# A change to a kernel

A Trainium2 kernel in raw Bass. Each change is traced through the code before it is run; then its result is given, and at the end why.

## The inputs

From the reference program:

~~~python
D_MODEL = 1024
BATCH = 1
SEQ = 256
DEPTH = 2
DEC_BATCH = 8
DEC_SEQ = 4
PAST_LEN = 1024
PAGE_SIZE = 128
N_EVEN = (DEPTH + 1) // 2
N_ODD = DEPTH // 2
HD_A = 64
D_A = D_MODEL // 2
H_A = D_A // HD_A
MOBA_BLOCK = 256
MOBA_TOPK = 3
Q_CHUNK = 16
N_BUCKETS = 32
MAX_DISTANCE = 128
C_CONV = D_MODEL // 2
CONV_W = 31
D_IN_EVEN = 3 * D_A + 2 * C_CONV
D_MIX_EVEN = D_A + C_CONV
D_GM = D_MODEL
GM_CHUNK = 128
G_C = 8
CG = D_GM // G_C
N_MEM = 256
H_X = 4
HD_X = D_MODEL // H_X
N_EXPERTS = 16
N_GROUPS = 4
EPG = N_EXPERTS // N_GROUPS
TOP_K = 2
D_FF = 512
ALPHA = (2 * DEPTH) ** 0.25
BETA = (8 * DEPTH) ** -0.25
LN_EPS = 1e-5
kernel_name = 'hybrid_moba_conv_gmlp_moe_decoder_step'
~~~

The reference program's inputs, by name, type and shape:

~~~text
x_prompt: float32 [1, 256, 1024]
x_sample: float32 [8, 4, 1024]
cache_k: float32 [1, 80, 128, 8, 64]
cache_v: float32 [1, 80, 128, 8, 64]
state_conv: float32 [1, 8, 30, 512]
cache_mem_k: float32 [2, 8, 256, 4, 256]
cache_mem_v: float32 [2, 8, 256, 4, 256]
page_table: int32 [8, 8]
mem_prompt: float32 [1, 256, 1024]
rel_bias: float32 [32, 8]
w_in_even: float32 [1, 1024, 2560]
conv_w: float32 [1, 31, 512]
conv_b: float32 [1, 512]
conv_ln_g: float32 [1, 512]
conv_ln_b: float32 [1, 512]
w_out_even: float32 [1, 1024, 1024]
w_in_odd: float32 [1, 1024, 2048]
sgu_ln_g: float32 [1, 1024]
sgu_ln_b: float32 [1, 1024]
sgu_w: float32 [1, 8, 128, 128]
sgu_b: float32 [1, 8, 128]
w_out_odd: float32 [1, 1024, 1024]
w_xq: float32 [2, 1024, 1024]
w_xkv: float32 [2, 1024, 2048]
w_xo: float32 [2, 1024, 1024]
w_router: float32 [1024, 16]
router_bias: float32 [16]
w_exp_gate: float32 [2, 16, 1024, 512]
w_exp_up: float32 [2, 16, 1024, 512]
w_exp_down: float32 [2, 16, 512, 1024]
ln_g: float32 [2, 3, 1024]
ln_b: float32 [2, 3, 1024]
~~~

## The kernel

This version passes the check below. Parts that the changes do not touch are left out, as marked.

~~~python
from contextlib import ExitStack
import numpy as np
import concourse.bass as bass
from concourse import mybir
ALU = mybir.AluOpType
ACT = mybir.ActivationFunctionType
X = mybir.AxisListType.X
F32 = mybir.dt.float32
I32 = mybir.dt.int32
BF16 = mybir.dt.bfloat16
P = 128
D = 1024
SEQ = 256
DB, DS = 8, 4
NTOK = SEQ + DB * DS
S0 = SEQ
DEPTH = 2
PAST, PAGE = 1024, 128
NPAGE = PAST // PAGE
# ... lines 20 to 24 left out
NE, NG, EPG, DFF = 16, 4, 4, 512
FT = D // P
ALPHA = (2 * DEPTH) ** 0.25
# ... lines 28 to 30 left out
SLOTS = 6
KSTEPS, XSTEPS = 16, 8
PROMPT_SCORES_AFTER, PROMPT_VALUES_AFTER, MEMORY_VALUES_AFTER = 1, 10, 5
# ... lines 34 to 41 stand in the diff
NXT = -(-NROW // P)
SETS = 3
NFURTHER = -(-NTOK // CAP) - 1
T_OH4, T_OHS = 0, 380
NTABLE = 380 + PAST + DB * DS
def bucket(n):
    n = np.maximum(n, 0)
    half = NB_BUCKET // 2
    nf = np.maximum(n, 1).astype(np.float32)
    large = half + (np.log(nf / np.float32(half)) / np.float32(np.log(MAXDIST / half))
                    * np.float32(NB_BUCKET - half)).astype(np.int32)
    return np.where(n < half, n, np.minimum(large, NB_BUCKET - 1))
def shape_constants():
    c = np.zeros((P, NCONST), np.float32)
    c[:, C_ID:C_ID + P] = np.eye(P)
    row = np.arange(P)
    b4, q = row // 32, row % 4
    for g in range(2):
        for b in range(DB):
            for j in range(DS):
                seen = (b == 4 * g + b4) & (j <= q)
                c[:, C_OWN + 32 * g + 4 * b + j] = np.where(seen, 0.0, NEG)
    c[:, C_IDX:C_IDX + 4] = np.arange(1, 5)
    c[:, C_FIRST:C_FIRST + 4] = np.arange(4, 0, -1)
    e = np.arange(4)
    c[:, C_TRI:C_TRI + 16] = (e[None, :] < e[:, None]).astype(np.float32).reshape(-1)
    c[:, C_BEFORE:C_BEFORE + P] = row[:, None] < row[None, :]
# ... lines 69 to 79 stand in the diff
        t[32 * j + bucket(n)[n >= 0], T_OH4 + np.arange(380)[n >= 0]] = 1
        k = np.arange(PAST)
        t[32 * j + bucket(PAST + j - k), T_OHS + k] = 1
        for b in range(DB):
            for i in range(j + 1):
                t[32 * j + bucket(np.array(j - i)), T_OHS + PAST + 4 * b + i] = 1
    return c, t
def unit_order():
    u = [("in_even", n) for n in (0, 1, 2, 4, 3)]
    u += [("K", g, c) for g in range(2) for c in range(4)]
    u += [("V", 0, c) for c in range(4)] + [("xkv", 0, 0)] + [("V", 1, c) for c in range(4)]
    u += [("xkv", 0, 1), ("xkv", 0, 2)]
    for l in range(DEPTH):
# ... lines 93 to 95 left out
        if l == 0:
            u += [("xkv", 0, 3)]
        u += [("xq", l, n) for n in range(2)]
        u += [("memK", l, g, h) for g in range(2) for h in range(2)]
# ... lines 100 to 109 stand in the diff
    def add(stage, n, owners):
        t.extend((stage, i, owners[i % len(owners)]) for i in range(n))
    def even():
        if len(t) % 2:
            t.append(("pad", len(t), "-"))
# ... lines 115 to 149 left out
    t.append(("mv0", 0, "s"))
    add("cvar", 1, "v")
    t.append(("mv0", 1, "s"))
    for l in range(DEPTH):
        if l:
# ... lines 155 to 160 stand in the diff
            add("vtok", 6, "vs")
# ... lines 162 to 169 stand in the diff
        add(f"xq{l}", 8, "vs")
        add(f"xs{l}", 4, "s")
        even()
        for n in range(4):
            t.append((f"xkt{l}", n, "SsVv"[n]))
        for i in range(XSTEPS):
            if i + 1 < XSTEPS:
                for n in range(4):
                    t.append((f"xkt{l}", 4 * (i + 1) + n, "SsVv"[n]))
            if i == MEMORY_VALUES_AFTER:
                for s, j in XPTPO:
                    t.append((f"{s}{l}", j, "vs"[j % 2]))
# ... lines 182 to 189 left out
        if l + 1 < DEPTH:
            add(f"memT{l + 1}", 8, "vs")
        add(f"var{3 * l + 1}", 1, "v")
        if l + 1 < DEPTH:
# ... lines 194 to 204 stand in the diff
        ("pt", 6), ("pt", 7), ("po", 2), ("po", 3)]
XPTPO = [("xpt", 0), ("xpt", 1), ("xpo", 0), ("xpt", 2), ("xpo", 1), ("xpt", 3), ("xpo", 2), ("xpo", 3)]
def build(nc, x_prompt, x_sample, cache_k, cache_v, state_conv, cache_mem_k, cache_mem_v, page_table,
# ... lines 208 to 212 left out
    units = unit_order()
    UIDX = {u: i for i, u in enumerate(units)}
# ... lines 215 to 223 left out
    with ExitStack() as ctx:
# ... lines 225 to 230 left out
        xT, zT, mixT, qT = (feats[:, FT * NTOK * i:FT * NTOK * (i + 1)].rearrange("p (f m) -> p f m", f=FT) for i in range(4))
        arena = sb("arena", [P, 17408])
        cst = sb("cst", [P, NCONST])
# ... lines 234 to 246 left out
        def view(off, *shape):
            n = int(np.prod(shape))
            v = arena[:, off:off + n]
            if len(shape) == 2:
                return v.rearrange("p (a b) -> p a b", b=shape[1])
            if len(shape) == 3:
                return v.rearrange("p (a b c) -> p a b c", b=shape[1], c=shape[2])
            return v
# ... lines 255 to 260 left out
        BIAS = view(4096, 8, 384)
# ... lines 262 to 274 left out
        PTP = view(16248, 2, 384)
# ... lines 276 to 291 left out
        PX = view(8192, 8, 256)
        XPT = view(10240, 2, 512)
# ... lines 294 to 297 left out
        YA, YB = view(0, 3, 1024), view(3072, 3, 1024)
        XTOK = view(8448, 3, 1024)
        POS = view(11520, 3, NE)
        COMB = view(11568, 3, NE)
        MASK = view(11616, 3, NE)
        PICK = view(11664, 3, NE)
        MORE = view(11712, NE)
        BASE = view(11728, NE)
        SCAN = view(11744, NE)
        ROW = view(11760, 2, 3)
        WT = view(11766, 2, 3)
# ... lines 309 to 316 stand in the diff
        ones = view(11904, P)
# ... lines 318 to 323 stand in the diff
        H = work[:, 768:1024]
        HT = work[:, 1024:1152].rearrange("p (j m) -> p j m", j=2)
        YS = work[:, 1152:1664]
        PT, EQA, EQB = (work[:, 1664 + 96 * i:1760 + 96 * i].rearrange("p (t m) -> p t m", m=CAP) for i in range(3))
        LEFT = work[:, 1952:1958].rearrange("p (a b) -> p a b", b=3)
        W4 = arena[0:DS, 10496:10528].rearrange("p (g t) -> p g t", g=8)
        W4R = arena[0:DS, 10528:10784].rearrange("p (g b t) -> p g b t", g=8, b=DB)
        GAMMA, BETA = view(12800, 1024), view(13824, 1024)
        vT = view(0, 8, NTOK)
        gvtok = view(2304, 3, 1024)
# ... lines 334 to 340 stand in the diff
        by_slot = dram("by_slot", NROW, D)
        unit_in = [sem(f"unit_in{i}") for i in range(SLOTS)]
# ... lines 343 to 382 left out
        mem_in = [sem(f"mem_in{l}") for l in range(DEPTH)]
# ... lines 384 to 391 left out
        steps_ready = sem("steps_ready")
# ... lines 393 to 404 left out
        class Chunks:
            def __init__(self, tag):
# ... lines 407 to 413 left out
                self.silu = sem(f"{tag}_silu")
# ... lines 415 to 446 left out
        def evacuated(eng, stage, i):
            eng.wait_ge(*emptied_by(TIDX[stage, i]))
# ... lines 449 to 453 left out
        def slot(u):
            return ring[:, u % SLOTS, :]
        def experts_in(j):
            return -(-(NE - j // 3) // SETS)
        LANDED, BEFORE = [], []
# ... lines 459 to 465 stand in the diff
        def place(l, p, j):
            u = UIDX["moe", l, 3 * p + j] if p < 2 else None
            return (slot(u), unit_in[u % SLOTS], BEFORE[u]) if p < 2 else (EXTRA[j], extra_in[j], 16 * experts_in(6) * l)
# ... lines 469 to 479 left out
        for l in range(DEPTH):
# ... lines 481 to 483 left out
            for n in range(2):
# ... lines 485 to 487 left out
                READER["xkv", l, n] = (f"mk{l}", 2 * n + 1)
                READER["xkv", l, 2 + n] = (f"mv{l}", 2 * n + 1)
        def slot_free(sp, u):
# ... lines 491 to 496 stand in the diff
            elif k[0] in ("V", "memV"):
                sp.wait_ge(values_used, 4 * k[1] + k[2] + 1 if k[0] == "V" else 8 + 4 * k[1] + 2 * k[2] + k[3] + 1)
            else:
                full(sp, *READER[k])
        block = ctx.enter_context(nc.Block())
        @block.sync
        def _(sp):
            sp.dma_start(xtok[:, 0:2, :], x_prompt[0].rearrange("(t p) d -> p t d", p=P)).then_inc(in_x, 16)
            sp.dma_start(xtok[0:32, 2, :], x_sample.rearrange("b s d -> (b s) d")).then_inc(in_x, 16)
            sp.dma_start(pages[:, :], page_table.rearrange("(a b) n -> a (b n)", a=1)).then_inc(in_pages, 16)
            def mat(w, n):
                return w[:, 512 * n:512 * n + 512].rearrange("(k p) n -> p k n", p=P)
            def load(u, dst8):
                kind = units[u]
                s = unit_in[u % SLOTS]
                if kind[0] in "KV":
                    cache = cache_k if kind[0] == "K" else cache_v
                    _, g, c = kind
                    for b4 in range(4):
                        for t in range(2):
                            at = (4 * g + b4) * NPAGE + 2 * c + t
                            page = sp.value_load(pages[0:1, at:at + 1], min_val=0, max_val=NPHYS - 1)
                            sp.dma_start(dst8[:, 2 * b4 + t, :],
                                         cache[0, bass.ds(page, 1)].rearrange("a t h d -> (a t) (h d)")).then_inc(s, 16)
                    return
                if kind[0] == "memK":
                    _, l, g, h = kind
                    d4 = slot(u).rearrange("p (b t n) -> p b t n", b=4, t=2)
                    for b4 in range(4):
                        rows = cache_mem_k[l, 4 * g + b4].rearrange("(t p) h d -> p t (h d)", p=P)
                        sp.dma_start(d4[:, b4], rows[:, :, 512 * h:512 * h + 512]).then_inc(s, 16)
                    return
                if kind[0] == "memV":
                    _, l, g, t = kind
                    d4 = slot(u).rearrange("p (b n) -> p b n", b=4)
                    for b4 in range(4):
                        rows = cache_mem_v[l, 4 * g + b4].rearrange("(t p) h d -> p t (h d)", p=P)
                        sp.dma_start(d4[:, b4], rows[:, t, :]).then_inc(s, 16)
# ... lines 535 to 539 left out
                else:
                    _, l, n = kind
                    src = mat({"out": (w_out_even, w_out_odd)[l][0], "xkv": w_xkv[l], "xq": w_xq[l],
                               "xo": w_xo[l]}[kind[0]], n)
# ... lines 544 to 549 stand in the diff
                    sp.wait_ge(kt_read, KSTEPS)
                    sp.dma_start(memtok[0], mem_prompt[0].rearrange("(t p) d -> p t d", p=P)).then_inc(mem_in[0], 16)
                if units[u][0] != "moe":
                    slot_free(sp, u)
                    load(u, slot(u).rearrange("p (k n) -> p k n", k=8))
                    u += 1
                    continue
                l = units[u][1]
                def expert(e, p, n):
                    for j in range(3):
                        where, landed, _ = place(l, p, j)
                        w = (w_exp_gate, w_exp_up, w_exp_down)[j]
                        sp.dma_start(where.rearrange("p (k n) -> p k n", k=(8, 8, 4)[j]),
                                     w[l, bass.ds(e, 1)].rearrange("a (k p) n -> p (a k) n", p=P)).then_inc(landed, 16)
                for p in range(2):
                    for j in range(3):
                        slot_free(sp, u + 3 * p + j)
                    expert(p, p, 0)
# ... lines 568 to 579 stand in the diff
            def mm(out, lhsT, rhs, first, last):
                return pe.matmul(out, lhsT, rhs, start=first, stop=last)
# ... lines 582 to 660 left out
            def turn_keys(i):
# ... lines 662 to 665 left out
                for b4 in range(4):
                    bank_free(pe, "kt", 4 * i + b4)
                    for f in range(2):
                        for t in range(2):
                            at = P * (2 * fp + f)
# ... lines 671 to 773 left out
            def memory_keys(l, tiles=range(4)):
                for i in range(8):
                    evacuated(pe, f"memT{l}", i)
                for i in tiles:
                    u = UIDX["xkv", l, i // 2]
                    W = slot(u).rearrange("p (k n) -> p k n", k=8)
                    arrived(pe, u)
                    bank_free(pe, f"mk{l}", i)
                    for c in range(2):
                        j = 2 * (i % 2) + c
                        for k in range(8):
                            last = mm(ACC(f"mk{l}", i)[:, 256 * c:256 * c + 256], W[:, k, P * j:P * j + P],
                                      memT[l][:, k, :], k == 0, k == 7)
                    last.then_inc(acc_full, 1)
            def memory_values(l, tiles=range(4)):
                for i in tiles:
                    n, t = i // 2, i % 2
                    u = UIDX["xkv", l, 2 + n]
                    W = slot(u).rearrange("p (k n) -> p k n", k=8)
                    arrived(pe, u)
                    bank_free(pe, f"mv{l}", i)
                    for k in range(8):
                        last = mm(ACC(f"mv{l}", i), memT[l][:, k, P * t:P * t + P], W[:, k, :], k == 0, k == 7)
                    last.then_inc(acc_full, 1)
            memory_turned(0)
            pe.wait_ge(ones_set, 2)
            memory_keys(0, (0, 1))
            sample_values(1)
            turn_rows(1)
            memory_keys(0, (2, 3))
            mean_tile("cmean", mixT[:, 4:8, :], ones_c, 4, lambda k:
                      pe.wait_ge(conv_step, 6 * (CW - 1) + 2 * k + 2) if k < 3 else pe.wait_ge(conv_pool, 2 * CW - 1))
            memory_values(0, (0,))
            mean_tile("cvar", zT, ones_c, 4, lambda k: pe.wait_ge(sq_c, 1))
            memory_values(0, (1,))
# ... lines 809 to 816 stand in the diff
                for n in range(2):
                    project(f"xq{l}", UIDX["xq", l, n], xT, 4 * n,
# ... lines 819 to 827 left out
                def turn_keys(i):
# ... lines 829 to 832 left out
                    for b4 in range(4):
                        bank_free(pe, f"xkt{l}", 4 * i + b4)
                        for f in range(2):
                            for t in range(2):
                                at = P * (2 * fp + f)
# ... lines 838 to 850 left out
                def values(g):
                    bank_free(pe, f"xspt{l}{g}", 0)
                    pe.wait_ge(probs, 3 + (DEPTH + 1) * l + 1 + g + 1)
# ... lines 854 to 872 left out
                def prompt_values():
                    pe.wait_ge(probs, 3 + (DEPTH + 1) * l + 1)
# ... lines 875 to 953 left out
            def experts(l):
                bank_free(pe, f"router{l}", 0)
                for t, r in enumerate(rows_of):
                    for k in range(8):
                        if t == 0:
                            pe.wait_ge(x_ready, xr(3 * l + 1) + k + 1)
                        last = mm(ACC(f"router{l}", 0)[0:r, NE * t:NE * t + NE], xT[:, k, P * t:P * t + r], wrt[:, k, :],
                                  k == 0, k == 7)
                last.then_inc(acc_full, 1)
                for i in range(6):
                    t, half = i // 2, i % 2
                    r = rows_of[t]
                    bank_free(pe, f"xtok{l}", i)
# ... lines 967 to 972 stand in the diff
                R = ACC(f"rank{l}", 0)
                for t in (3, 0, 1, 2):
                    for s_ in range(min(t + 1, 3)):
# ... lines 976 to 983 stand in the diff
                pick(S, 0)
                turn_picked(S, 0)
                def expert(e, p, n):
                    W = []
                    for j in range(3):
# ... lines 989 to 996 stand in the diff
                        pick(S, c + 1)
                        turn_h(S, c)
                        turn_picked(S, c + 1)
# ... lines 1000 to 1014 stand in the diff
                            if f == 0:
# ... lines 1016 to 1018 left out
            for l in range(DEPTH):
                if l:
                    for n in range(2):
                        project("u", UIDX["in_odd", n], xT, 4 * n, lambda k: evacuated(pe, f"xf{l - 1}", k))
# ... lines 1023 to 1028 stand in the diff
                        bank_free(pe, "wm", i)
                        for g in range(4):
                            last = pe.transpose(ACC("wm", i)[:, P * g:P * g + P], WLD[:, 4 * i + g, :], ident)
# ... lines 1032 to 1034 left out
                    for g in range(8):
                        last = mm(ACC("wbd", 0)[0:32, 32 * g:32 * g + 32], W4R[:, g].rearrange("p b t -> p (b t)"),
                                  cst[0:DS, C_REP:C_REP + 32], True, True)
# ... lines 1038 to 1084 left out
        def common(eng, who):
# ... lines 1086 to 1107 left out
            return dict(
# ... lines 1109 to 1122 left out
                mk=lambda l: evac(eng, who, f"mk{l}", 4, lambda i, a: copy(
                    mkT[l][:, 2 * i:2 * i + 2, :], a.rearrange("p (f m) -> p f m", f=2))),
                mv=lambda l: evac(eng, who, f"mv{l}", 4, lambda i, a: copy(
# ... lines 1126 to 1136 left out
        def sample_rows(eng, who, g):
# ... lines 1138 to 1140 left out
            for f in range(4):
                for r in range(2):
                    rr = slice(64 * r, 64 * r + 64)
                    h = 2 * f + r
                    ins = copy(mixT[rr, f, S0 + 16 * g:S0 + 16 * g + 16].rearrange("p (b q) -> p b q", b=4),
                               a[rr, f, :, 4 * h:4 * h + 4])
            ins.then_inc(emptied[who], 1)
        def ptpo(eng, who, table, l=None):
            copy = copier(eng, who)
            for s, i in table:
# ... lines 1151 to 1155 left out
                if s == "pt":
                    if i >= 2:
                        full(eng, "po", i // 2 - 1)
                    ins = copy(PTP[:, i % 2, :], a[:, 0:384])
                elif s == "po":
                    ins = copy(mixT[:, i, 0:SEQ], a[:, 0:SEQ])
                elif s == "xpt":
                    if i >= 2:
                        full(eng, f"xpo{l}", i - 2)
                    ins = copy(XPT[:, i % 2, :], a)
                else:
                    ins = copy(mixT[:, 2 * i:2 * i + 2, 0:SEQ], a.rearrange("p (f q) -> p f q", f=2))
                ins.then_inc(emptied[who], 1)
        @block.vector
        def _(dve):
            steps = [0]
            def link(ins):
                steps[0] += 1
                ins.then_inc(dve_step, 1)
                dve.wait_ge(dve_step, steps[0])
            taps = [(w, f, part) for w in range(CW) for f in range(3) for part in range(2)]
            def conv_taps(n):
                for _ in range(min(n, len(taps) - done[0])):
# ... lines 1179 to 1182 left out
                    if w:
                        dve.wait_ge(conv_step, done[0] - 5)
                        ins = dve.scalar_tensor_tensor(out=y, in0=u, scalar=tap, in1=y, op0=ALU.mult, op1=ALU.add)
                    else:
                        ins = dve.tensor_scalar(y, u, tap, cparT[:, f, 31:32], ALU.mult, ALU.add)
                    ins.then_inc(conv_step, 1)
# ... lines 1189 to 1233 left out
            for i in range(4):
                full(dve, "dbias", i)
                a = ACC("dbias", i).rearrange("p (m h) -> p h m", h=8)
                ins = dve.tensor_copy(BIAS[:, :, 128 + 64 * i:192 + 64 * i], a)
                if i >= 2:
                    ins = dve.tensor_copy(BIAS[:, :, 64 * i - 128:64 * i - 64], a)
                ins.then_inc(emptied["v"], 1)
# ... lines 1241 to 1253 left out
            def sample_softmax(g):
# ... lines 1255 to 1265 left out
                dve.tensor_scalar(nb, pen, sm, None, ALU.subtract).then_inc(negmax, 1)
# ... lines 1267 to 1289 left out
            dve.tensor_tensor(SALL[:, :, 128:384], SALL[:, :, 128:384],
                              st[:, 56:64].unsqueeze(2).to_broadcast([P, 8, 256]), ALU.mult).then_inc(probs, 1)
# ... lines 1292 to 1300 left out
            def center(stage, zz, n, done, step):
                full(dve, stage, 0)
                m = ACC(stage, 0)[:, 0:NTOK].unsqueeze(1).to_broadcast([P, step, NTOK])
                for c in range(0, n, step):
                    ins = dve.tensor_tensor(zz[:, c:c + step, :], zz[:, c:c + step, :], m, ALU.subtract)
                    ins.then_inc(done if c + step < n else emptied["v"], 1)
# ... lines 1307 to 1327 left out
            for l in range(DEPTH):
# ... lines 1329 to 1380 left out
                dve.tensor_tensor(PX, PX, st[:, 48:56].unsqueeze(2).to_broadcast([P, 8, 256]), ALU.mult).then_inc(probs, 1)
# ... lines 1382 to 1390 left out
                def mem_rows(g):
                    dve.wait_ge(values_used, 8 + 4 * l + 2 * g + 2)
                    dve.tensor_copy(XPV[:, 1, :], psN[:, :]).then_inc(xpv_ready, 1)
                    for half in range(2):
                        full(dve, f"xpvt{l}{g}", half)
                        a = ACC(f"xpvt{l}{g}", half).rearrange("p (f b c) -> p f b c", f=4, b=4)
                        for f in range(4):
                            h = 2 * half + f // 2
                            ins = dve.tensor_copy(mixT[:, 4 * half + f, S0 + 16 * g:S0 + 16 * g + 16].rearrange("p (b q) -> p b q", b=4),
                                                  a[:, f, :, 4 * h:4 * h + 4])
                        ins.then_inc(emptied["v"], 1)
# ... lines 1402 to 1417 left out
                dve.memset(ones, 1.0).then_inc(ones_ready, 1)
# ... lines 1419 to 1446 left out
                link(dve.tensor_reduce(mx, g3, X, ALU.max))
                link(dve.tensor_tensor(v3, g3, mx.unsqueeze(2).to_broadcast([P, 3, 4]), ALU.is_equal))
                link(dve.tensor_tensor(v3, v3, cst[:, C_FIRST:C_FIRST + 4].unsqueeze(1).to_broadcast([P, 3, 4]), ALU.mult))
                link(dve.tensor_reduce(mx, v3, X, ALU.max))
                link(dve.tensor_tensor(b3, v3, mx.unsqueeze(2).to_broadcast([P, 3, 4]), ALU.is_equal))
                link(dve.tensor_tensor(top.rearrange("p (g e) -> p g e", e=4), top.rearrange("p (g e) -> p g e", e=4),
                                       best.unsqueeze(2).to_broadcast([P, 12, 4]), ALU.mult))
                once = cst[:, C_ONCE:C_ONCE + 48].rearrange("p (t e) -> p t e", t=3)
                dve.tensor_tensor(MASK, top.rearrange("p (t e) -> p t e", t=3), once, ALU.mult).then_inc(comb_ready, 1)
                full(dve, f"rank{l}", 0)
                R = ACC(f"rank{l}", 0)
# ... lines 1458 to 1467 stand in the diff
                link(dve.tensor_tensor(POS, POS, MASK, ALU.mult))
                dve.tensor_reduce(ROW[:, 0, :], POS, X, ALU.max)
                link(dve.tensor_reduce(ROW[:, 1, :], POS, X, ALU.add))
                link(dve.tensor_tensor(ROW[:, 1, :], ROW[:, 1, :], ROW[:, 0, :], ALU.subtract))
                S = chunks[l]
                row = cst[:, C_ROW:C_ROW + CAP].unsqueeze(1).to_broadcast([P, 3, CAP])
# ... lines 1474 to 1476 left out
                def compare(c):
                    dve.tensor_tensor(EQA, LEFT[:, 0, :].unsqueeze(2).to_broadcast([P, 3, CAP]), row, ALU.is_equal)
                    dve.tensor_tensor(EQB, LEFT[:, 1, :].unsqueeze(2).to_broadcast([P, 3, CAP]), row, ALU.is_equal)                       .then_inc(S.compared, 1)
                    dve.wait_ge(S.compared, c + 1)
                    dve.tensor_tensor(PT, EQA, EQB, ALU.add)
# ... lines 1482 to 1490 stand in the diff
                dve.wait_ge(S.picked, 1)
# ... lines 1492 to 1494 left out
                link(dve.tensor_reduce(mx, tmp.rearrange("p (t e) -> p t e", t=3), X, ALU.add))
                link(dve.reciprocal(mx, mx))
                link(dve.tensor_tensor(COMB, tmp.rearrange("p (t e) -> p t e", t=3),
                                       mx.unsqueeze(2).to_broadcast([P, 3, NE]), ALU.mult))
                for pick in range(2):
                    link(dve.tensor_tensor(PICK, POS, ROW[:, pick, :].unsqueeze(2).to_broadcast([P, 3, NE]), ALU.is_equal))
                    link(dve.tensor_tensor(PICK, PICK, COMB, ALU.mult))
                    link(dve.tensor_reduce(WT[:, pick, :], PICK, X, ALU.add))
                def chunk(c):
                    dve.wait_ge(S.silu, c + 1)
# ... lines 1505 to 1511 left out
                dve.wait_ge(steps_ready, l + 1)
# ... lines 1513 to 1521 left out
                def z_rows(t):
# ... lines 1523 to 1528 left out
                    for half in range(2):
                        ins = dve.bn_stats(STATS[0:r, t, half, :], YA[0:r, t, 512 * half:512 * half + 512])
# ... lines 1531 to 1558 left out
        def _(act):
            cm = common(act, "s")
            act.dma_start(cst[:, :], const).then_inc(in_const, 16)
# ... lines 1562 to 1598 left out
            def memory_keys(l, tiles):
                for i in tiles:
                    full(act, f"mk{l}", i)
                    act.activation(mkT[l][:, 2 * i:2 * i + 2, :], ACC(f"mk{l}", i).rearrange("p (f m) -> p f m", f=2), ACT.Copy)\
                        .then_inc(emptied["s"], 1)
# ... lines 1604 to 1619 left out
            def memory_values(l, tiles):
                for i in tiles:
                    full(act, f"mv{l}", i)
                    act.activation(mvtok[l][:, i % 2, 512 * (i // 2):512 * (i // 2) + 512], ACC(f"mv{l}", i), ACT.Copy)\
                        .then_inc(emptied["s"], 1)
# ... lines 1625 to 1642 left out
            def finish(nth):
                root(std_ready, f"var{nth}")
                for f in range(8):
                    act.wait_ge(scaled, 8 * turn_of(nth) + f + 1)
                    act.activation(xT[:, f, :], zT[:, f, :], ACT.Identity, bias=parT[:, f, 6 + nth:7 + nth]).then_inc(x_ready, 1)
# ... lines 1648 to 1652 left out
            for l in range(DEPTH):
                if l:
# ... lines 1655 to 1660 left out
                    for c in range(4):
                        if c < 3:
                            act.wait_ge(cen_v, c + 1)
# ... lines 1664 to 1677 stand in the diff
                cm["xq"](l)
                nm = 3 + 6 * l
                for h in range(4):
                    act.wait_ge(negmax, nm + h + 1)
                    for t in range(2):
                        ins = act.activation(PX[:, 2 * h + t, :], ACC(f"xs{l}", h)[:, 256 * t:256 * t + 256], ACT.Exp,
                                             bias=st[:, 16 + 2 * h + t:17 + 2 * h + t],
                                             accum_out=st[:, 32 + 2 * h + t:33 + 2 * h + t])
                    ins.then_inc(emptied["s"], 1)
# ... lines 1687 to 1703 left out
                if l + 1 < DEPTH:
                    cm["memT"](l + 1)
                finish(3 * l + 1)
                if l + 1 < DEPTH:
                    memory_keys(l + 1, (0,))
                full(act, f"router{l}", 0)
                act.wait_ge(scores_set, l + 1)
                act.activation(RT[:, 48:80], ACC(f"router{l}", 0)[:, 0:32], ACT.Sigmoid)
                act.activation(RT[0:32, 80:96], ACC(f"router{l}", 0)[0:32, 32:48], ACT.Sigmoid)\
# ... lines 1713 to 1719 stand in the diff
                    act.activation(XR, psN[:, 0:256], ACT.Copy).then_inc(S.rows_out, 1)
                    act.wait_ge(S.rows_turned, c + 1)
                    act.activation(XS, psN[:, 0:256].rearrange("p (j m) -> p j m", j=2), ACT.Copy).then_inc(S.rows, 1)
# ... lines 1723 to 1746 stand in the diff
                        scale=parT[:, f, 3 * l + 2:3 * l + 3]))
        @block.gpsimd
        def _(pool):
# ... lines 1750 to 1759 left out
            pool.dma_start(rbias[:, :], router_bias.rearrange("(a e) -> a e", a=1).to_broadcast([P, NE])).then_inc(in_misc, 16)
# ... lines 1761 to 1798 left out
            for l in range(DEPTH):
# ... lines 1800 to 1816 left out
                if l + 1 == DEPTH:
                    pool.dma_start(GAMMA, ln_g[l, 2:3].to_broadcast([P, D])).then_inc(ln_rows, 16)
                    pool.dma_start(BETA, ln_b[l, 2:3].to_broadcast([P, D])).then_inc(ln_rows, 16)
                S = chunks[l]
                pool.wait_ge(slots_zero, 16 * NXT)
                pool.wait_ge(steps_ready, l + 1)
                last = pool.value_load(LASTI[0:1, 0:1], min_val=NE - 1, max_val=NCHUNK - 1)
                def store(rows, at):
                    for q in range(4):
                        pool.dma_start(by_slot[rows, 256 * q:256 * q + 256], YS[32 * q:32 * q + 32, at]).then_inc(S.stored, 16)
# ... lines 1827 to 1833 left out
                pool.tensor_tensor(SPARE, LASTF[0:1], LASTF[0:1], ALU.add).then_inc(all_stored, 1)
                pool.wait_ge(all_stored, l + 1)
                for t, r in enumerate(rows_of):
                    for pick, to in ((0, YA), (1, YB)):
                        pool.indirect_dma_start(to[0:r, t, :], None, by_slot,
                                                bass.IndirectOffsetOnAxis(IDX[0:r, pick, t:t + 1], 0)).then_inc(gathered[t], 16)
                if l == 0:
# ... lines 1841 to 1848 left out
                    pool.tensor_copy(W4R, W4.unsqueeze(2).to_broadcast([DS, 8, DB, DS])).then_inc(w_masked, 1)
# ... lines 1850 to 1864 left out
            pool.wait_ge(out_mem, 32 * DEPTH)
# ... lines 1866 to 1872 left out
def kernel(**inputs):
# ... lines 1874 to 1880 left out
    for name in _INS + list(consts):
        a = _np.ascontiguousarray(inputs[name] if name in inputs else consts[name])
        arrays[f"in_{name}"] = a
        args.append(nc.dram_tensor(f"in_{name}", a.shape, _mybir.dt.from_np(a.dtype), kind="ExternalInput").ap())
    for i, shape in enumerate(_OUTS):
        args.append(nc.dram_tensor(f"out_{i}", shape, _mybir.dt.float32, kind="ExternalOutput").ap())
# ... lines 1887 to 1889 left out
~~~

## The check

Each version is built for the chip and then run in the instruction-level simulator with its race detector on. The run must end, and the outputs must be finite and agree with the reference within bounds. A version can fail by a data race, a semaphore race, a deadlock, NaN or inf, wrong values, a read of memory that it has not written, or a refusal by the build. The simulator fills memory that was never written with NaN and refuses most reads of bytes that still belong to an earlier tile. The race detector takes semaphore waits and drains, with what follows from them, as order. Queue order serves between TensorE's matmuls and transposes, except in the row-tile case below; on another engine it does not order a compute instruction's write after an earlier compute instruction's read, whatever the distance. It also counts as data races, when nothing orders them, two engines on one PSUM bank and 32-partition quadrant, reads included; two matmuls from different row tiles of one tiling mode into one bank and quadrant; and two Pool instructions in which different Q7 cores both read or both write the same 16 partitions, the cores being counted from each operand's start partition. A wait on an engine's compute instruction covers its earlier compute instructions. Most reads of SBUF or PSUM bytes last written under another tensor's name are refused, padding included.

## Change 1, to the kernel above

~~~diff
--- before.py
+++ after.py
@@ -34,8 +34,8 @@
 UNIT = 8 * 512
 NACC = 4
 C_ID, C_OWN, C_IDX, C_FIRST, C_TRI = 0, 128, 192, 196, 200
-C_BEFORE, C_ONCE, C_LIMIT, C_PLACE, C_BLOCK, C_REP, C_ROW = 216, 344, 392, 400, 416, 448, 480
-NCONST = 512
+C_BEFORE, C_ONCE, C_LIMIT, C_PLACE, C_BLOCK, C_REP, C_ROW, C_FIXED = 216, 344, 392, 400, 416, 448, 480, 512
+NCONST = 528
 CAP = 32
 NCHUNK = NE + (2 * NTOK - NE) // CAP
 NROW = CAP * NCHUNK
@@ -69,11 +69,12 @@
     c[:, C_ONCE:C_ONCE + 48] = 1
     c[32:, C_ONCE + 32:C_ONCE + 48] = 0
     c[:, C_LIMIT:C_LIMIT + NFURTHER] = CAP * np.arange(1, NFURTHER + 1) + 0.5
-    c[:, C_PLACE:C_PLACE + NE] = CAP * np.arange(NE)
+    c[:, C_PLACE:C_PLACE + NE] = np.arange(NE)
     r = np.arange(32)
     c[:32, C_BLOCK:C_BLOCK + 32] = (r[:, None] // 4 == r[None, :] // 4) & (r[:, None] <= r[None, :])
     c[:4, C_REP:C_REP + 32] = np.tile(np.eye(4), 8)
     c[:, C_ROW:C_ROW + CAP] = np.arange(CAP)
+    c[:, C_FIXED:C_FIXED + SETS] = 1000 * np.arange(SETS, 0, -1)
     t = np.zeros((P, NTABLE), np.float32)
     for j in range(4):
         n = np.arange(380) - 252 + 128 - j
@@ -100,10 +101,10 @@
         u += [("memV", l, g, t) for g in range(2) for t in range(2)]
         u += [("xo", l, n) for n in range(2)]
         if l + 1 < DEPTH:
-            u += [("xkv", l + 1, n) for n in range(2)]
+            u += [("xkv", l + 1, 0)]
         u += [("moe", l, n) for n in range(SLOTS)]
         if l + 1 < DEPTH:
-            u += [("xkv", l + 1, n) for n in range(2, 4)]
+            u += [("pass", l, n) for n in range(3)] + [("xkv", l + 1, n) for n in range(1, 4)]
     return u
 def tile_order():
     t = []
@@ -155,6 +156,7 @@
             add("u", 8, "s")
             add("vv", 8, "s")
             add("vmean", 1, "v")
+            t.append((f"mv{l}", 2, "s"))
             add("vvar", 1, "v")
             add("wm", 2, "v")
             add("wbd", 1, "v")
@@ -162,8 +164,7 @@
             add("mix", 8, "v")
         add(f"o{l}", 8, "v")
         add(f"mean{3 * l}", 1, "v")
-        if l == 0:
-            t.append((f"mv{l}", 2, "s"))
+        t.append((f"mv{l}", 2 + l, "s"))
         add(f"var{3 * l}", 1, "v")
         if l == 0:
             t.append((f"mv{l}", 3, "s"))
@@ -194,11 +195,11 @@
             t.append((f"mk{l + 1}", 0, "s"))
         add(f"router{l}", 1, "s")
         add(f"xtok{l}", 6, "s")
+        if l + 1 < DEPTH:
+            t.append((f"mk{l + 1}", 1, "s"))
         add(f"rank{l}", 1, "v")
         if l + 1 < DEPTH:
-            t += [(f"mk{l + 1}", n, "s") for n in (1, 2, 3)]
-        if l + 1 < DEPTH:
-            add(f"mv{l + 1}", 4, "s")
+            t += [(f"mk{l + 1}", n, "s") for n in (2, 3)] + [(f"mv{l + 1}", n, "s") for n in (0, 1)]
             add(f"xf{l}", 8, "vs")
     return t
 PTPO = [("pt", 0), ("pt", 1), ("pt", 2), ("pt", 3), ("po", 0), ("pt", 4), ("pt", 5), ("po", 1),
@@ -309,8 +310,8 @@
         IDX = arena[:, 11772:11778].bitcast(I32).rearrange("p (a b) -> p a b", b=3)
         LASTF = view(11778, 1)
         SPARE = arena[0:1, 11779:11780]
-        STEPS = view(11780, 2 * NE)
-        STEPI, LASTI = arena[:, 11812:11844].bitcast(I32), arena[:, 11844:11845].bitcast(I32)
+        STEPI = arena[:, 11780:11828].bitcast(I32).rearrange("p (j e) -> p j e", j=3)
+        LASTI = arena[:, 11844:11845].bitcast(I32)
         STATS = view(11848, 3, 2, 6)
         MV = view(11884, 3, 2)
         VE, SD, RS, NM = (view(11890 + 3 * i, 3) for i in range(4))
@@ -318,6 +319,12 @@
         OVER = view(12032, NE, NFURTHER)
         RT = arena[:, 12128:12128 + 672]
         work = zT.rearrange("p f m -> p (f m)")
+        spare = xT.rearrange("p f m -> p (f m)")
+        STEPS = spare[:, 0:3 * NE].rearrange("p (j e) -> p j e", j=3)
+        CHOSEN = spare[:, 64:64 + NE * NE].rearrange("p (a b) -> p a b", b=NE)
+        PLACED = spare[:, 320:320 + 3 * NE * NE].rearrange("p (j a b) -> p j a b", j=3, b=NE)
+        LOADS = spare[:, 1088:1088 + 3 * NE].rearrange("p (j e) -> p j e", j=3)
+        KEY, AT, CHUNKS = (spare[:, 1136 + NE * i:1136 + NE * (i + 1)] for i in range(3))
         XS = work[:, 0:256].rearrange("p (j m) -> p j m", j=2)
         XR = work[:, 256:512]
         SG = work[:, 512:768]
@@ -334,7 +341,7 @@
         WLD = view(8448, 8, 128)
         BSG = view(9472, 8, 128)
         WBD = arena[0:32, 14848:15104].rearrange("p (g t) -> p g t", g=8)
-        WMT = view(15104, 8, 128)
+        WMT = view(10784, 8, 128)
         rows_of = [P, P, DB * DS]
         def dram(name, *shape):
             return nc.dram_tensor(name, shape, F32, kind="Internal").ap()
@@ -459,7 +466,7 @@
         total = [0] * SLOTS
         for n, k in enumerate(units):
             BEFORE.append(total[n % SLOTS])
-            total[n % SLOTS] += 16 * (8 if k[0] in "KV" else 4 if k[0][:3] == "mem" else experts_in(k[2]) if k[0] == "moe" else 1)
+            total[n % SLOTS] += 16 * (8 if k[0] in "KV" else 4 if k[0][:3] == "mem" else experts_in(k[2]) if k[0] == "moe" else k[0] != "pass")
             LANDED.append(total[n % SLOTS])
         def arrived(eng, u):
             eng.wait_ge(unit_in[u % SLOTS], LANDED[u])
@@ -491,6 +498,8 @@
             if u < SLOTS:
                 return
             k = units[u - SLOTS]
+            if k[0] == "pass":
+                k = units[u - 2 * SLOTS]
             if k[0] == "moe":
                 p = k[2] // 3
                 sp.wait_ge(expert_used, NE * k[1] + p + 1 + SETS * (experts_in(3 * p) - 1))
@@ -544,6 +553,9 @@
                 sp.dma_start(dst8, src).then_inc(s, 16)
             u = 0
             while u < len(units):
+                if units[u][0] == "pass":
+                    u += 1
+                    continue
                 if units[u] == ("K", 0, 0):
                     sp.wait_ge(in_pages, 16)
                 if u == UIDX["V", 0, 0] + SLOTS:
@@ -568,12 +580,17 @@
                 full(sp, f"var{3 * l + 1}", 0)
                 sp.wait_ge(out_mem, 32 * (l + 1))
                 expert(2, 2, 0)
+                def expert_at(at):
+                    return sp.value_load(STEPI[0:1, 0, at], min_val=0, max_val=NE - 1)
+                sp.wait_ge(steps_ready, l + 1)
                 with sp.Fori(1, NE // SETS) as n:
                     for p in range(SETS):
+                        e = expert_at(bass.ds(SETS * n + p, 1))
                         sp.wait_ge(expert_used, NE * l + 1 + p + SETS * (n - 1))
-                        expert(SETS * n + p, p, n)
+                        expert(e, p, n)
+                e = expert_at(slice(NE - 1, NE))
                 sp.wait_ge(expert_used, NE * l + NE - SETS)
-                expert(NE - 1, 0, NE // SETS)
+                expert(e, 0, NE // SETS)
                 u += SLOTS
         @block.tensor
         def _(pe):
@@ -809,8 +826,7 @@
             def cross(l):
                 nth = 3 * l + 1
                 mean_tile(f"mean{3 * l}", zT, ones_d[:, :], 8, lambda k: evacuated(pe, f"o{l}", k))
-                if l == 0:
-                    memory_values(l, (2,))
+                memory_values(l, (2 + l,))
                 mean_tile(f"var{3 * l}", mixT, ones_d[:, :], 8, lambda k: pe.wait_ge(squared, 4 * turn_of(3 * l) + k // 2 + 1))
                 if l == 0:
                     memory_values(l, (3,))
@@ -967,6 +983,8 @@
                     for f in range(4):
                         last = pe.transpose(ACC(f"xtok{l}", i)[0:r, P * f:P * f + P], xT[:, 4 * half + f, P * t:P * t + r], ident)
                     last.then_inc(acc_full, 1)
+                if l + 1 < DEPTH:
+                    memory_keys(l + 1, (1,))
                 pe.wait_ge(ones_ready, l + 1)
                 pe.wait_ge(comb_ready, l + 1)
                 bank_free(pe, f"rank{l}", 0)
@@ -976,8 +994,6 @@
                         last = mm(R[:, NE * t:NE * t + NE], cst[:, C_BEFORE:C_BEFORE + P] if s_ == t else ones,
                                   MASK[:, s_, :], s_ == 0, s_ == min(t, 2))
                 last.then_inc(acc_full, 1)
-                if l + 1 < DEPTH:
-                    memory_keys(l + 1, (1, 2, 3))
                 S = chunks[l]
                 for i in range(6):
                     evacuated(pe, f"xtok{l}", i)
@@ -989,8 +1005,8 @@
                         where, landed, before = place(l, p, j)
                         W.append(where.rearrange("p (k n) -> p k n", k=(8, 8, 4)[j]))
                         pe.wait_ge(landed, before + 16 + 16 * n)
-                    extra = pe.value_load(STEPI[0:1, bass.ds(2 * e, 1)], min_val=0, max_val=NFURTHER)
-                    first = pe.value_load(STEPI[0:1, bass.ds(2 * e + 1, 1)], min_val=0, max_val=NCHUNK - 1)
+                    extra = pe.value_load(STEPI[0:1, 1, bass.ds(e, 1)], min_val=0, max_val=NFURTHER)
+                    first = pe.value_load(STEPI[0:1, 2, bass.ds(e, 1)], min_val=0, max_val=NCHUNK - 1)
                     with pe.Fori(0, extra + 1) as j:
                         c = first + j
                         gate_and_up(S, c, W[0], W[1])
@@ -1000,15 +1016,16 @@
                         down(S, c, W[2])
                     mark(expert_used)
                 pe.wait_ge(steps_ready, l + 1)
-                for i in range(3 if l + 1 < DEPTH else 0):
-                    evacuated(pe, f"mk{l + 1}", i + 1)
+                if l + 1 < DEPTH:
+                    evacuated(pe, f"mk{l + 1}", 1)
                 evacuated(pe, f"rank{l}", 0)
                 with pe.Fori(0, NE // SETS) as n:
                     for p in range(SETS):
                         expert(SETS * n + p, p, n)
                 expert(NE - 1, 0, NE // SETS)
                 if l + 1 < DEPTH:
-                    memory_values(l + 1)
+                    memory_keys(l + 1, (2, 3))
+                    memory_values(l + 1, (0, 1))
                     for f in range(8):
                         bank_free(pe, f"xf{l}", f)
                         for t, r in enumerate(rows_of):
@@ -1023,6 +1040,7 @@
                     for n in range(2):
                         project("vv", UIDX["in_odd", 2 + n], xT, 4 * n)
                     mean_tile("vmean", vT, ones_d[:, :], 8, lambda k: evacuated(pe, "vv", k))
+                    memory_values(l, (2,))
                     mean_tile("vvar", mixT, ones_d[:, :], 8, lambda k: pe.wait_ge(sq_v, k // 2 + 1))
                     pe.wait_ge(w_masked, 1)
                     for i in range(2):
@@ -1458,10 +1476,21 @@
                 limits = cst[:, C_LIMIT:C_LIMIT + NFURTHER].unsqueeze(1).to_broadcast([P, NE, NFURTHER])
                 link(dve.tensor_tensor(OVER, R[:, 48:64].unsqueeze(2).to_broadcast([P, NE, NFURTHER]), limits, ALU.is_gt))
                 link(dve.tensor_reduce(MORE, OVER, X, ALU.add))
-                link(dve.tensor_tensor_scan(SCAN, ones[:, 0:NE], MORE, 0.0, ALU.mult, ALU.add))
-                link(dve.tensor_tensor(SCAN, SCAN, MORE, ALU.subtract))
-                link(dve.scalar_tensor_tensor(out=BASE, in0=SCAN, scalar=float(CAP), in1=cst[:, C_PLACE:C_PLACE + NE],
+                link(dve.scalar_tensor_tensor(out=KEY, in0=MORE, scalar=float(NE), in1=cst[:, C_PLACE:C_PLACE + NE],
                                               op0=ALU.mult, op1=ALU.add))
+                dve.tensor_scalar(CHUNKS, MORE, 1.0, None, ALU.add)
+                link(dve.tensor_tensor(CHOSEN[:, :, SETS:], KEY[:, SETS:].unsqueeze(1).to_broadcast([P, NE, NE - SETS]),
+                                       KEY.unsqueeze(2).to_broadcast([P, NE, NE - SETS]), ALU.is_lt))
+                link(dve.tensor_reduce(KEY, CHOSEN[:, :, SETS:], X, ALU.add))
+                link(dve.tensor_scalar(KEY, KEY, 2.0, 0.5 - (NE - SETS - 1), ALU.mult, ALU.add))
+                link(dve.tensor_tensor(KEY, KEY, KEY, ALU.mult))
+                link(dve.tensor_tensor(KEY, KEY, cst[:, C_FIXED:C_FIXED + NE], ALU.add))
+                link(dve.tensor_tensor(CHOSEN, KEY.unsqueeze(1).to_broadcast([P, NE, NE]),
+                                       KEY.unsqueeze(2).to_broadcast([P, NE, NE]), ALU.is_gt))
+                dve.tensor_reduce(AT, CHOSEN, X, ALU.add)
+                link(dve.tensor_tensor(PLACED[:, 0], CHOSEN, CHUNKS.unsqueeze(1).to_broadcast([P, NE, NE]), ALU.mult))
+                link(dve.tensor_reduce(LOADS[:, 2, :], PLACED[:, 0], X, ALU.add))
+                link(dve.tensor_scalar(BASE, LOADS[:, 2, :], float(CAP), None, ALU.mult))
                 dve.tensor_tensor(POS, R[:, 0:48].rearrange("p (t e) -> p t e", t=3),
                                   BASE.unsqueeze(1).to_broadcast([P, 3, NE]), ALU.add).then_inc(emptied["v"], 1)
                 evacuated(dve, f"rank{l}", 0)
@@ -1482,9 +1511,16 @@
                     dve.tensor_scalar(LEFT, LEFT, -float(CAP), None, ALU.add).then_inc(S.table, 1)
                 link(dve.tensor_copy(LEFT, ROW))
                 compare(0)
-                link(dve.tensor_copy(STEPS.rearrange("p (e j) -> p e j", j=2)[:, :, 0], MORE))
-                link(dve.tensor_scalar(STEPS.rearrange("p (e j) -> p e j", j=2)[:, :, 1], BASE, 1.0 / CAP, None, ALU.mult))
-                link(dve.tensor_tensor(LASTF, MORE[:, NE - 1:NE], STEPS[:, 2 * NE - 1:2 * NE], ALU.add))
+                dve.tensor_copy(LOADS[:, 0, :], cst[:, C_PLACE:C_PLACE + NE])
+                dve.tensor_copy(LOADS[:, 1, :], MORE)
+                dve.tensor_reduce(LASTF, CHUNKS, X, ALU.add)
+                link(dve.tensor_tensor(CHOSEN, AT.unsqueeze(1).to_broadcast([P, NE, NE]),
+                                       cst[:, C_PLACE:C_PLACE + NE].unsqueeze(2).to_broadcast([P, NE, NE]), ALU.is_equal))
+                dve.tensor_scalar(LASTF, LASTF, 1.0, None, ALU.subtract)
+                for j in range(3):
+                    ins = dve.tensor_tensor(PLACED[:, j], CHOSEN, LOADS[:, j, :].unsqueeze(1).to_broadcast([P, NE, NE]), ALU.mult)
+                link(ins)
+                link(dve.tensor_reduce(STEPS, PLACED, X, ALU.add))
                 dve.tensor_copy(IDX, ROW)
                 dve.tensor_copy(STEPI, STEPS)
                 dve.tensor_copy(LASTI, LASTF).then_inc(steps_ready, 1)
@@ -1664,14 +1700,14 @@
                         else:
                             evacuated(act, "vmean", 0)
                         act.activation(mixT[:, 2 * c:2 * c + 2, :], vT[:, 2 * c:2 * c + 2, :], ACT.Square).then_inc(sq_v, 1)
+                    memory_values(l, (2,))
                     root(std_v, "vvar")
                     for f in range(8):
                         act.wait_ge(scl_v, f + 1)
                         act.activation(vT[:, f, :], vT[:, f, :], ACT.Identity, bias=parT[:, f, 13:14]).then_inc(vn_ready, 1)
                     cm["vtok"]()
                 squares(3 * l)
-                if l == 0:
-                    memory_values(l, (2,))
+                memory_values(l, (2 + l,))
                 finish(3 * l)
                 if l == 0:
                     memory_values(l, (3,))
@@ -1713,7 +1749,7 @@
                     .then_inc(emptied["s"], 1)
                 cm["xtok"](l)
                 if l + 1 < DEPTH:
-                    memory_keys(l + 1, (1, 2, 3))
+                    memory_keys(l + 1, (1,))
                 S = chunks[l]
                 def rows_in_order(c):
                     act.wait_ge(S.picked, c + 1)
@@ -1723,24 +1759,28 @@
                 rows_in_order(0)
                 act.wait_ge(steps_ready, l + 1)
                 last = act.value_load(LASTI[0:1, 0:1], min_val=NE - 1, max_val=NCHUNK - 1)
-                with act.Fori(0, last + 1) as c:
+                def silu(c):
                     act.wait_ge(S.gate_up, c + 1)
                     act.activation(SG[64:128, :], psS[0:64, 0, 0:256], ACT.Silu).then_inc(S.silu, 1)
+                silu(0)
+                rows_in_order(1)
+                with act.Fori(1, last + 1) as c:
+                    silu(c)
                     rows_in_order(c + 1)
                 act.activation(XTOK[:, 0:2, :], XTOK[:, 0:2, :], ACT.Copy, scale=ALPHA)
                 act.activation(XTOK[0:32, 2, :], XTOK[0:32, 2, :], ACT.Copy, scale=ALPHA).then_inc(x_scaled, 1)
                 if l + 1 < DEPTH:
-                    memory_values(l + 1, (0, 1))
+                    memory_keys(l + 1, (2,))
                 for t, r in enumerate(rows_of):
                     act.wait_ge(var_ready, 3 * l + t + 1)
                     act.activation(SD[0:r, t:t + 1], VE[0:r, t:t + 1], ACT.Sqrt).then_inc(sd_ready, 1)
                     if l + 1 < DEPTH and t == 0:
-                        memory_values(l + 1, (2,))
+                        memory_keys(l + 1, (3,))
                     if t:
                         norm_rows(l, t - 1)
                 norm_rows(l, 2)
                 if l + 1 < DEPTH:
-                    memory_values(l + 1, (3,))
+                    memory_values(l + 1, (0, 1))
                 if l + 1 < DEPTH:
                     evac(act, "s", f"xf{l}", 8, lambda f, a: act.activation(
                         xT[:, f, :], a[:, 0:NTOK], ACT.Identity, bias=parT[:, f, 3 * l + 8:3 * l + 9],
~~~

### Trace

1. The hunks in order, without judgement.
- Constants: `C_FIXED` at 512 and `NCONST` at 528; `C_PLACE` becomes 0..15 instead of 32 times that; `C_FIXED` holds 3000, 2000, 1000 and then zeros.
- `unit_order`: before the experts of layer 0 only `("xkv", 1, 0)` remains. After them come three `("pass", 0, n)` and then `("xkv", 1, 1..3)`.
- `tile_order`: `mv1` 2 goes after `vmean`, `mv1` 3 after `mean3`, `mk1` 1 after `xtok0`; `mk1` 2, 3 and `mv1` 0, 1 go before `xf0`.
- Views: `STEPI` is [P,3,16] at 11780, and scratch views lie on `xT`. `WMT` moves to 10784.
- Counts and `slot_free`: a pass counts 0, and a slot behind a pass looks two rounds back.
- SP: skips passes, waits on `steps_ready`, and loads experts by number from `STEPI`.
- PE: `memory_keys` and `memory_values` are split as in the tile order; `STEPI` indices change.
- DVE: the experts are ranked and placed by a computed order.
- ACT: the first `silu` is peeled from the loop and the evacuations are reordered.

2. Constants and ranking. `cst[:, C_FIXED:C_FIXED + NE]` reads 512..528, inside `NCONST`. `KEY = 16*MORE + e` is distinct. Counting over the 13 experts 3..15 gives ranks 0..12 for these, and `2r + 0.5 - 12` squared gives 132.25, 90.25, ... 156.25, all distinct. Experts 0..2 may have rank 13, giving at most 210.25, so with 3000, 2000, 1000 they stay at positions 0, 1, 2. That agrees with the static `expert(p, p, 0)` and `expert(2, 2, 0)`.

3. Do chunk numbers still run in order? `CHOSEN[a,b] = KEY[b] > KEY[a]`, so `AT` is the position, and `LOADS[:, 2]` sums `CHUNKS` of the experts ahead. `first` at position 0 is 0, and each next position starts where the last one ended. `LASTF` is the sum of `CHUNKS` minus 1, at most 32. PE's `c = first + j` therefore runs 0, 1, 2, ... to `last`, as ACT's loop does. The second `CHOSEN` is `AT[b] == a`, so `STEPS` holds expert, extra and first by position. PE reads rows 1 and 2 and SP row 0. This agrees.

4. DVE hazards. `CHUNKS` and `AT` are unlinked, but each is followed by a link on a later DVE instruction, and that wait covers the earlier ones. The three `PLACED` writes are covered by `link(ins)`. `LASTF` is covered for its subtraction by the link on `CHOSEN`, and for its copy by later links. The second write of `CHOSEN` follows linked readers. Closed.

5. Scratch on `xT`: columns 0..1184 of 2304. Is PE still reading `xT`? The first write, `KEY`, comes after `full(dve, f"rank{l}", 0)`. PE issues the router and `xtok` before the rank matmuls, which raise the same `acc_full`, so those reads are done. ACT's writes of `xT` were waited for through `x_ready` by the router. `xf0` rewrites `xT` after the experts, long after `steps_ready`. Closed on the printed lines.

6. `WMT` at 10784..11808 ends on `STEPI` (11780..11828) and covers the tail of `XTOK`. At layer 1 DVE writes it after `full` of `wm`, behind `xf0` on PE. `xf0` needs the norm of layer 0, and PE had waited for the last expert's DMA, issued after SP's last `value_load`. `W4R` ends at 10784. No overlap in time is found.

7. SP and `steps_ready`. Does that value need an SP load behind the wait? PE before the rank does `memory_keys(1, (1,))`, which reads `("xkv", 1, 0)`, loaded before the experts. No cycle. The loop covers positions 3..14 and the tail takes 15, with waits on `expert_used` 1..12 and 13. Agrees.

8. Ring slots after layer 0's experts. Let M be the index of `("moe", 0, 0)`. Then M..M+5 are moe, M+6..M+8 are pass, and M+9, M+10, M+11 are `xkv` 1, 2, 3 of layer 1. These last three sit on the slots of moe 3..5, freed at `expert_used` 2 + 3*4 = 14, which PE reaches. A unit behind a pass looks at moe 0..2: 1 + 3*5 = 16, reached too.

9. What comes next? Lines 93 to 95 are left out, but the printed rest of the loop holds neither `in_odd` nor `out`, and it starts with `xkv 0 3`, `xq`. PE uses `UIDX["in_odd", n]` and `UIDX["in_odd", 2 + n]` for n in 0, 1, so there are four. `mat` takes 512 columns per unit and `o1` has 8 tiles of 128, so `out` has two. Six units M+12..M+17 therefore stand before `xq` of layer 1, and the last of them, in whichever order, has M+11 as its predecessor: `("xkv", 1, 3)`.

10. When is that slot free? `slot_free` goes to `full(sp, *READER[k])`, with `READER["xkv", l, 2 + n] = (f"mv{l}", 2 * n + 1)`, so SP waits for `mv1` tile 3. Before the change all four `mv1` tiles were made straight after the experts, ahead of `xf0`. Now `memory_values(l, (2 + l,))` makes tile 3 inside `cross(1)`, after `mean_tile(f"mean{3 * l}", ... evacuated(pe, f"o{l}", k))` for k = 0..7.

11. Does PE need unit M+17 before that? `u` and `vv` need the four `in_odd`, and `o1` tiles need both `out` units; all of them precede `mean3`. With `in_odd` first, M+17 is `("out", 1, 1)`, needed for `o1` tiles 4..7. SP holds its DMA until `mv1` 3 is full; PE holds `mv1` 3 behind `o1` 7. `acc_full` is counted in tile order, and `mv1` 3 stands after `o1` and `mean3` there as well, so no other increments can meet the wait. SP issues in order, and nothing else loads the unit.

12. Could layer 0 have the same shape and yet run? There `("xkv", 0, 3)` is listed after lines 93 to 95, hence after `out`, so no `out` unit waits on its slot. The same lateness in layer 1 is not matched by its place in `unit_order`. The cycle stands.

13. Remaining places. ACT's peeled loop does `silu(0)`, `rows_in_order(1)`, then c from 1 to `last`; the sequence is unchanged. ACT's `mk1` 2, 3, `mv1` 0, 1 and `xf0` follow PE's order. `mv1` 2 after `vmean` reads `xkv` 3, which has landed by then.

14. The arithmetic and scratch reuse hold. The cycle of steps 10 and 11 depends on no schedule: SP waits for a tile that PE can make only after the weights SP has not loaded. The forecast is a hang in layer 1.

Verdict before the run: it deadlocks (chance of passing: 4 in 100).

### Result

The version deadlocked.

~~~text
DeadlockException: Deadlock detected!
simulate(): machine quiescent with 21 timeline(s) still parked — deadlock:
  core 0 I-2072: parked on SemWait { wait: SyncWait { sync_type: semaphore, id: 107, ant_name: Some("acc_full"), wait_mode: sem_ge_imm, wait_value: Some(313), wait_reg: None }, receive_overhead_ns: 0 }
  core 0 I-5557: parked on SemWait { wait: SyncWait { sync_type: semaphore, id: 103, ant_name: Some("unit_in3"), wait_mode: sem_ge_imm, wait_value: Some(608), wait_reg: None }, receive_overhead_ns: 12 }
  core 0 I-7992: parked on SemWait { wait: SyncWait { sync_type: semaphore, id: 107, ant_name: Some("acc_full"), wait_mode: sem_ge_imm, wait_value: Some(308), wait_reg: None }, receive_overhead_ns: 7 }
  core 0 I-8979: parked on SemWait { wait: SyncWait { sync_type: semaphore, id: 133, ant_name: Some("centered"), wait_mode: sem_ge_imm, wait_value: Some(7), wait_reg: None }, receive_overhead_ns: 8 }
[cut]
~~~

## Trying a fix

Steps 10 and 11 found this. The wait on `unit_in3` for 608 is for the last `out` unit of layer 1, index 57 with the likely left-out order. `acc_full` 308 and 313, five tiles apart, fit `o1` 4 and `mv1` 3.

~~~diff
--- before.py
+++ after.py
@@ -158,4 +158,5 @@
             add("vmean", 1, "v")
             t.append((f"mv{l}", 2, "s"))
+            t.append((f"mv{l}", 3, "s"))
             add("vvar", 1, "v")
             add("wm", 2, "v")
@@ -165,5 +166,6 @@
         add(f"o{l}", 8, "v")
         add(f"mean{3 * l}", 1, "v")
-        t.append((f"mv{l}", 2 + l, "s"))
+        if l == 0:
+            t.append((f"mv{l}", 2, "s"))
         add(f"var{3 * l}", 1, "v")
         if l == 0:
@@ -827,5 +829,6 @@
                 nth = 3 * l + 1
                 mean_tile(f"mean{3 * l}", zT, ones_d[:, :], 8, lambda k: evacuated(pe, f"o{l}", k))
-                memory_values(l, (2 + l,))
+                if l == 0:
+                    memory_values(l, (2,))
                 mean_tile(f"var{3 * l}", mixT, ones_d[:, :], 8, lambda k: pe.wait_ge(squared, 4 * turn_of(3 * l) + k // 2 + 1))
                 if l == 0:
@@ -1041,5 +1044,5 @@
                         project("vv", UIDX["in_odd", 2 + n], xT, 4 * n)
                     mean_tile("vmean", vT, ones_d[:, :], 8, lambda k: evacuated(pe, "vv", k))
-                    memory_values(l, (2,))
+                    memory_values(l, (2, 3))
                     mean_tile("vvar", mixT, ones_d[:, :], 8, lambda k: pe.wait_ge(sq_v, k // 2 + 1))
                     pe.wait_ge(w_masked, 1)
@@ -1701,5 +1704,5 @@
                             evacuated(act, "vmean", 0)
                         act.activation(mixT[:, 2 * c:2 * c + 2, :], vT[:, 2 * c:2 * c + 2, :], ACT.Square).then_inc(sq_v, 1)
-                    memory_values(l, (2,))
+                    memory_values(l, (2, 3))
                     root(std_v, "vvar")
                     for f in range(8):
@@ -1708,5 +1711,6 @@
                     cm["vtok"]()
                 squares(3 * l)
-                memory_values(l, (2 + l,))
+                if l == 0:
+                    memory_values(l, (2,))
                 finish(3 * l)
                 if l == 0:
~~~

Tile 3 of `mv1` now follows tile 2, before `vvar`, in the tile order, on PE and on ACT. It needs only `("xkv", 1, 3)`, so SP can load the last `out` unit before `o1`. The tiles from `vvar` to `mean3` move one accumulator on; their number before the next `even()` is unchanged. The left-out places of `memT` and `mvtok`, and a fault hidden behind the hang, remain the risk. Chance of passing: 82 in 100.

The patched version passed the check.

The run confirms that the hang is gone and that no second fault stood behind it in this check; a chip was not tried. The patch cures the cycle. It gives up only the `mv1` 3 work between `mean3` and `var3`. After `vvar` would likely do too. The forecast's "It needs only" is too narrow: `bank_free(pe, f"mv{l}", i)` waits as well. The order of `in_odd` and `out` was guessed from left-out lines.

## Why change 1 failed

The rule that decides is in the code's semaphore waits: a queue issues in order, so SP's wait in `slot_free` holds back the load, and TensorE's wait for that load holds back everything it issues later, the awaited tile included. Before the change `memory_values(l + 1)` ran right after the experts, ahead of `xf0` and so of the `u`, `vv` and `o1` tiles of layer 1. A chip would hang too: the Trainium skill (Debugging Trainium Hangs) names unsatisfiable waits as a cause.

The trace in hindsight. The forecast of a hang in layer 1 was right, and steps 10 and 11 decided it.

Rechecked and holding: 14 and 16 in step 8, the waits 1 to 12 and 13 in step 7, 210.25 in step 2, the last chunk 32 in step 3, and column 1184 in step 5.

Steps 9 and 11 rested on left-out lines for the six units and for `in_odd` standing first; the awaited count of slot 3 bears out a unit of one DMA at 57. The failing run reached layer 1, so the expert loop did not hang in layer 0. The hang itself did not judge the ranking values of steps 2 and 3; the patched version keeps them, and its outputs agreed with the reference. The wait on `centered` 7 is not explained by printed lines.

To carry over. When a consumer of a ring slot is moved later, find the unit that reuses the slot and check that nothing issued ahead of the moved consumer on its engine needs that unit, or a unit queued behind it.
